# A change to a kernel

A Trainium2 kernel in raw Bass. Each change is traced through the code before it is run; then its result is given, and at the end why.

## The inputs

From the reference program:

~~~python
D_MODEL = 1024
BATCH = 1
SEQ = 2048
DEPTH = 2
N_A_LAYERS = DEPTH // 2
N_B_LAYERS = DEPTH - N_A_LAYERS
A_HEADS = 8
A_DK = 128
A_DV = 128
A_QK = A_HEADS * A_DK
A_V = A_HEADS * A_DV
A_CONV = 4
A_CONV_CH = 2 * A_QK + A_V
A_CHUNK = 64
A_IN = 2 * A_QK + 2 * A_V + 2 * A_HEADS
B_HEADS = 16
B_DH = 64
B_W = B_HEADS * B_DH
B_BLOCK = 128
B_IN = 2 * B_W
KV_IN = 2 * B_W + B_HEADS
NORM_EPS = 1e-6
kernel_name = "yoco_gdn_fox_sandwich_adaln"
_drawn_inputs = setup_inputs
def setup_inputs(seed: int = 0) -> dict:
    key = jax.random.key(seed)
    ks = iter(jax.random.split(key, 40))
    D = D_MODEL
    na, nb = N_A_LAYERS, N_B_LAYERS
    def nrm(shape, scale):
        return scale * jax.random.normal(next(ks), shape, jnp.float32)
    x = nrm((BATCH, SEQ, D), 1.0)
    c = nrm((BATCH, D), 1.0)
    a_mod_w = nrm((na, D, 3 * D), 0.5 * D ** -0.5)
    a_mod_b = nrm((na, 3 * D), 0.02)
    a_pre_g = 1.0 + nrm((na, D), 0.05)
    a_post_g = 1.0 + nrm((na, D), 0.05)
    a_w_in = nrm((na, D, A_IN), D ** -0.5)
    a_conv_w = nrm((na, A_CONV, A_CONV_CH), A_CONV ** -0.5)
    a_a_log = jnp.log(jax.random.uniform(next(ks), (na, A_HEADS), jnp.float32, 1.0, 16.0))
    dt = jnp.exp(jax.random.uniform(next(ks), (na, A_HEADS), jnp.float32, math.log(1e-3), math.log(0.1)))
    a_dt_bias = dt + jnp.log(-jnp.expm1(-dt))
    a_o_gain = 1.0 + nrm((na, A_DV), 0.05)
    a_w_out = nrm((na, A_V, D), A_V ** -0.5)
    kv_mod_w = nrm((D, 2 * D), 0.5 * D ** -0.5)
    kv_mod_b = nrm((2 * D,), 0.02)
    kv_norm_g = 1.0 + nrm((D,), 0.05)
    kv_w = jnp.concatenate([nrm((D, 2 * B_W), D ** -0.5), nrm((D, B_HEADS), 0.1 * D ** -0.5)], axis=1)
    kv_b_f = jax.random.uniform(next(ks), (B_HEADS,), jnp.float32, 1.0, 6.0)
    b_mod_w = nrm((nb, D, 3 * D), 0.5 * D ** -0.5)
    b_mod_b = nrm((nb, 3 * D), 0.02)
    b_pre_g = 1.0 + nrm((nb, D), 0.05)
    b_post_g = 1.0 + nrm((nb, D), 0.05)
    b_w_in = nrm((nb, D, B_IN), D ** -0.5)
    b_w_out = nrm((nb, B_W, D), B_W ** -0.5)
    return {"x": x, "c": c,
            "a_mod_w": a_mod_w, "a_mod_b": a_mod_b, "a_pre_g": a_pre_g, "a_post_g": a_post_g,
            "a_w_in": a_w_in, "a_conv_w": a_conv_w, "a_a_log": a_a_log, "a_dt_bias": a_dt_bias,
            "a_o_gain": a_o_gain, "a_w_out": a_w_out,
            "kv_mod_w": kv_mod_w, "kv_mod_b": kv_mod_b, "kv_norm_g": kv_norm_g, "kv_w": kv_w,
            "kv_b_f": kv_b_f,
            "b_mod_w": b_mod_w, "b_mod_b": b_mod_b, "b_pre_g": b_pre_g, "b_post_g": b_post_g,
            "b_w_in": b_w_in, "b_w_out": b_w_out}
def setup_inputs(seed=0):
    import zlib
    import numpy as np
    out = dict(_drawn_inputs(seed))
    spreads = {}
    factors = {'a_post_g': 3.306,
     'a_o_gain': 3.317,
     'kv_mod_b': 3.79,
     'kv_norm_g': 4.288,
     'b_mod_b': 2.873,
     'b_pre_g': 3.5,
     'b_post_g': 3.694}
    for name, (base, spread) in spreads.items():
        noise = np.random.default_rng([zlib.crc32(name.encode()), seed]).standard_normal(out[name].shape)
        drawn = base * np.exp(spread * noise) if base else spread * noise
        out[name] = __import__('jax').numpy.asarray(drawn.astype(out[name].dtype))
    for name, factor in factors.items():
        out[name] = (out[name] * factor).astype(out[name].dtype)
    return out
~~~

## The kernel

This version passes the check below. Parts that the changes do not touch are left out, as marked.

~~~python
# ... lines 1 to 3 stand in the diff
from concourse import mybir
F32 = mybir.dt.float32
F32R = mybir.dt.float32r
BF16 = mybir.dt.bfloat16
U8 = mybir.dt.uint8
ALU = mybir.AluOpType
ACT = mybir.ActivationFunctionType
AX = mybir.AxisListType
P = 128
D = 1024
KC = D // P
SEQ = 2048
BLK = 512
NB = SEQ // BLK
NT = SEQ // P
AH = 8
BH = 16
DH = 64
EPS = 1e-6
BIG = 1.0e30
class Stage:
# ... lines 25 to 33 left out
    def sb(self, name, shape, dt=F32):
        return self.ctx.enter_context(self.nc.sbuf_tensor(f"{self.name}_{name}", shape, dt))
    def ps(self, name, shape, dt=F32):
        return self.ctx.enter_context(self.nc.psum_tensor(f"{self.name}_{name}", shape, dt))
    def sem(self, name):
        self.sems.append(self.nc.alloc_semaphore(f"{self.name}_{name}"))
        return self.sems[-1]
    def pool_sem(self, name):
        return self.nc.alloc_semaphore(f"{self.name}_{name}")
# ... lines 43 to 46 left out
        self.eng, self.sem, self.base, self.n = eng, sem, 0, 0
# ... lines 48 to 52 left out
    def wait(self):
        self.eng.wait_ge(self.sem, self.base + self.n)
def make_identity(pool, ident, sem):
    pool.memset(ident, 0.0).then_inc(sem, 1)
# ... lines 57 to 59 left out
class Modulated:
    def __init__(self, st, s_xnT, s_mod, gain, shift_at, scale_at, scratch):
        self.st, self.nc = st, st.nc
# ... lines 63 to 74 left out
        for n, at in ((1, self.scale_at), (2, self.shift_at)):
# ... lines 76 to 87 left out
    def scale(self, act):
        a = self.nc.scalar
        act.wait_ge(self.cols_ok, 2)
        for m in range(NB * KC):
# ... lines 92 to 95 left out
            if m % 2 == 0:
                act.wait_ge(self.scaled, m + 1)
                a.activation(high, x, ACT.Copy).then_inc(self.rounded[0], 1)
    def make_columns(self, dve):
        v = self.nc.vector
        dve.wait_ge(self.cols_in, 48)
        v.tensor_scalar(self.cols[:, 1], self.cols[:, 1], 1.0, None, ALU.add).then_inc(self.cols_ok, 1)
        dve.wait_ge(self.cols_ok, 1)
        v.tensor_tensor(self.cols[:, 0], self.cols[:, 0], self.cols[:, 1], ALU.mult).then_inc(self.cols_ok, 1)
# ... lines 105 to 117 left out
        ins = nc.tensor.matmul(out, w_low[:, k], h_high[:, k], start=False, stop=k == KC - 1)
    return ins
class Mark:
    def __init__(self, st, name, per=1):
        self.sem, self.per = st.sem(name), per
    def done(self, ins):
        return ins.then_inc(self.sem, 1)
    def wait(self, eng, rnd, part=0):
        if rnd >= 0:
            eng.wait_ge(self.sem, rnd * self.per + part + 1)
HG = AH // 2
NC = SEQ // P
SB = 32
# ... lines 131 to 140 left out
def deltanet_projection(nc, x, c_cols, mods, s_mod, a_pre_g, a_w_in, a_conv_w, gate_cols, s_qkv, s_z, s_abT, s_G, s_cols, s_qh, s_PT, s_D,
                        s_X, s_B5, s_B6):
    QK, V = 2 * AH, AH
    QW, QS = D // 4, P // 4
    TILES = QK + 2 * V
    FIRST = QK + 2
# ... lines 147 to 153 left out
    with Stage(nc, "pa") as st:
# ... lines 155 to 163 left out
        ones, ident = st.sb("ones", [P, P]), st.sb("ident", [P, P])
        eps, lnscale, hcol = st.sb("eps", [P, 1]), st.sb("lnscale", [P, 1]), st.sb("hcol", [P, 3])
        gbuf = [st.sb(f"gb{s}", [P, AH, P]) for s in range(2)]
        PT = st.sb("PT", [P, AH, P])
        Bd, X, prod = st.sb("Bd", [P, SB, SB]), st.sb("X", [P, SB, SB]), st.sb("prod", [P, 15 * 16])
# ... lines 169 to 175 left out
        xs = [ybuf[:, 3:3 + D], ybuf[:, 3 + D:3 + 2 * D], flat_tile(gbuf[0]), flat_tile(gbuf[1]), flat_tile(PT), flat_tile(X),
# ... lines 177 to 187 left out
        convolved, silu_done, squared, summed, rooted, scaled = (Mark(st, n) for n in (
# ... lines 189 to 191 left out
        gates_dve, gates_act, turned, nn_ok, g_stored, cols_stored = (st.sem(n) for n in (
# ... lines 193 to 217 left out
        def _(sp):
# ... lines 219 to 321 left out
        def _(pool):
# ... lines 323 to 753 left out
class Event:
    def __init__(self, st, name, per=2, credit=0):
        self.sem, self.per, self.credit = st.sem(name), per, credit
    def wait(self, eng, rnd, part, back=0):
        value = rnd * self.per + (part + 1 + self.credit - back * self.per)
        assert not isinstance(value, int) or value > 0
        eng.wait_ge(self.sem, value)
    def done(self, ins):
        return ins.then_inc(self.sem, 1)
    def give_credit(self, eng):
        if self.credit:
            eng.sem_inc(self.sem, self.credit)
def delta_rule(nc, s_qkv, s_z, s_cols, s_qh, s_PT, s_X, s_B5, s_B6, o_gain, s_uT):
    C = P
    with Stage(nc, "dr") as st:
        cols = st.sb("cols", [P, 4, NC, AH])
        ident, ones = st.sb("ident", [P, P]), st.sb("ones", [P, P])
# ... lines 771 to 778 left out
        R, VN, S, sq, rt, U = (st.sb(n, [P, AH, C]) for n in ("R", "VN", "S", "sq", "rt", "U"))
# ... lines 780 to 790 left out
        ga_ok, u_ok = mark("ga_ok", 2), mark("u_ok", 2)
# ... lines 792 to 815 left out
            def store(c):
                for g in range(2):
                    u_ok.wait(sp, c, g)
                    sp.dma_start(s_uT[g * HG * P:(g + 1) * HG * P, c * C:(c + 1) * C].rearrange("(h p) s -> p h s", p=P),
                                 U[:, group(g)]).then_inc(stored[g], 16)
# ... lines 821 to 1004 left out
            def normalize(c):
                for g in range(2):
                    root_ok.wait(dve, c, g)
                    ga_ok.wait(dve, c, g)
                    u_ok.done(v.tensor_tensor(flat(U, g), flat(U, g), flat(rt, g), ALU.mult))
# ... lines 1010 to 1029 left out
            def gate(c, g):
                sq_ok.wait(dve, c, g)
                dve.wait_ge(q_in[c % 2], 48 * (c // 2 + 1))
                if c:
                    dve.wait_ge(stored[g], 16 * c)
                ga_ok.done(stt(flat(U, g), psO[:, g], gain[:, 0:1], flat(z[c % 2], g), ALU.mult, ALU.mult))
# ... lines 1036 to 1143 left out
def output_projection(nc, name, s_uT, w_out, s_mod, gate_at, post_g, x, x_out, s_xnT):
    WS = 4
    with Stage(nc, name) as st:
        ident, eps = st.sb("ident", [P, P]), st.sb("eps", [P, 1])
        w_high, w_low = st.sb("w_high", [P, KC, D], F32R), st.sb("w_low", [P, KC, D], F32R)
        wraw = st.sb("wraw", [P, WS, D])
        gate, post = st.sb("gate", [P, D]), st.sb("post", [P, D])
# ... lines 1151 to 1155 left out
        y, turned = st.ps("y", [P, 2, D]), st.ps("turned", [P, 2, D])
# ... lines 1157 to 1162 left out
        ev = lambda n, per=1, credit=0: Event(st, n, per, credit)
        u_split, y_ok, r_ok, out_ok = ev("u_split"), ev("y_ok", credit=2), ev("r_ok"), ev("out_ok", credit=2)
        r2_ok, xn_ok, turned_ok, xT_ok = ev("r2_ok"), ev("xn_ok"), ev("turned_ok", credit=2), ev("xT_ok", credit=2)
# ... lines 1166 to 1173 left out
        def _(pool):
# ... lines 1175 to 1193 left out
        def _(sp):
# ... lines 1195 to 1201 left out
            def store(c, i, s, last):
                out_ok.wait(sp, c, 0)
                sp.sem_inc(sp_passed, 1)
                sp.dma_start(x_out[bass.ds(c * P, P), :], xo[:, s]).then_inc(x_stored[s], 16)
                if s_xnT is not None:
                    xT_ok.wait(sp, c, 0)
                    sp.sem_inc(sp_passed, 1)
                    sp.dma_start(s_xnT.rearrange("(k p) t -> p k t", p=P)[:, :, bass.ds(c * P, P)],
                                 xT[:, s].rearrange("p (k t) -> p k t", k=KC)).then_inc(t_stored[s], 16)
# ... lines 1211 to 1215 left out
        def project(pe, c, s, first=False):
# ... lines 1217 to 1228 left out
        def _(pe):
            project(pe, 0, 0, True)
            pe.wait_ge(ident_ok, 3)
            def body(c, i, s, last):
                if not (last and s == 1):
                    project(pe, c + 1, 1 - s)
                if s_xnT is not None:
                    xn_ok.wait(pe, c, 0)
                    xT_ok.wait(pe, c, 0, back=2)
                    for k in range(KC):
                        ins = nc.tensor.transpose(turned[:, s, k * P:(k + 1) * P], xn[:, s, k * P:(k + 1) * P], ident[:, :])
                    turned_ok.done(ins)
            loop(pe, 0, body)
        @block.vector
        def _(dve):
# ... lines 1244 to 1262 left out
            def body(c, i, s, last):
# ... lines 1264 to 1289 left out
        def _(act):
# ... lines 1291 to 1297 left out
            per = 5 if s_xnT is not None else 2
# ... lines 1299 to 1304 left out
            def body(c, i, s, last):
                per = 2 if s_xnT is None else 4
                steps.restart(c * per)
                y_ok.wait(act, c, 0)
                out_ok.wait(act, c, 0, back=2)
                root(y[:, s], s, r_ok, c)
                if s_xnT is not None:
                    out_ok.wait(act, c, 0)
                    turned_ok.wait(act, c, 0, back=2)
                    root(xo[:, s], 2 + s, r2_ok, c)
            loop(act, 0, body)
def plain_projection(nc, name, s_xnT, s_mod, gain, shift_at, scale_at, w, first_scale, s_split, second, s_second,
# ... lines 1317 to 1322 left out
    with Stage(nc, name) as st:
# ... lines 1324 to 1329 left out
        bias, ones = st.sb("bias", [BH, 1]), st.sb("ones", [BH, 1])
        ident = st.sb("ident", [P, P])
        y, turned = st.ps("y", [P, NB, BLK]), st.ps("turned", [P, NB, BLK])
        w_first, w_in, g_in = (st.pool_sem(n) for n in ("w_first", "w_in", "g_in"))
        ident_ok, w_split = st.sem("ident_ok"), st.sem("w_split")
        bank_full, bank_free, turned_ok, copied = (st.sem(n) for n in ("bank_full", "bank_free", "turned_ok", "copied"))
# ... lines 1336 to 1343 left out
        def _(pool):
# ... lines 1345 to 1355 left out
        def _(sp):
# ... lines 1357 to 1361 left out
            for T in range(HALF):
                sp.wait_ge(parts_ok, T + 3)
                for a in range(2):
                    for low in range(2):
                        at = (2 * T + a) * P + (1 - low) * DH
                        sp.dma_start(s_split[at:at + DH, :], parts[a * DH:(a + 1) * DH, low].bitcast(F32)).then_inc(p_stored, 16)
# ... lines 1368 to 1397 left out
        def turn(pe, T):
# ... lines 1399 to 1404 left out
            ins.then_inc(turned_ok, 1)
        @block.tensor
        def _(pe):
# ... lines 1408 to 1425 left out
        def copy_turned(dve, T):
            i = T - HALF
            dve.wait_ge(turned_ok, i + 1)
            dve.wait_ge(stored[i % 2], 16 * (i // 2) + 16)
            dve.wait_ge(p_stored, 64 * (HALF + 1))
            nc.vector.tensor_copy(parts[:, i % 2].bitcast(F32), turned[:, :].rearrange("p a b -> p (a b)")).then_inc(copied, 1)
        @block.vector
        def _(dve):
            v = nc.vector
            dve.sem_inc(bank_free, NB)
            dve.sem_inc(parts_ok, 2)
# ... lines 1437 to 1457 left out
            for T in range(HALF, TILES):
# ... lines 1459 to 1469 left out
                if finish and T == HALF + 1:
                    dve.wait_ge(raw_in, 16)
                    v.memset(ones[:, :], 1.0).then_inc(gates_ok, 1)
                    v.scalar_tensor_tensor(e, x, -1.0, x, ALU.mult, ALU.max).then_inc(abs_ok, 1)
                if finish and T == HALF + 4:
# ... lines 1475 to 1479 left out
                    v.tensor_tensor_scan(x, ones[:, 0:1].to_broadcast([BH, SEQ]), e, 0.0, ALU.mult, ALU.add).then_inc(gates_ok, 1)
# ... lines 1481 to 1487 left out
        def _(act):
            a = nc.scalar
            def evacuate(T, slot, func, scale, rows=P, **more):
                for n in range(NB):
                    act.wait_ge(bank_full, T * NB + (n + 1))
                    a.activation(obuf[0:rows, slot, n * BLK:(n + 1) * BLK], y[0:rows, n], func, scale=scale, **more)\
                     .then_inc(bank_free, 1)
            h.scale(act)
            act.wait_ge(h.made, NB * KC)
            with act.Fori(0, HALF // 2) as i:
                for t in range(2):
                    act.wait_ge(parts_ok, i * 2 + (t + 1))
                    evacuate(i * 2 + t, t, ACT.Copy, first_scale)
            for T in range(HALF, TILES):
                i = T - HALF
                act.wait_ge(parts_ok, min(T, HALF + 1) + 1)
                if by_token and i >= 2:
                    act.wait_ge(turned_ok, i - 1)
                if not by_token:
                    act.wait_ge(stored[T % 2], 16 * (i // 2) + 16)
                evacuate(T, T % 2, ACT.Copy if by_token else ACT.Silu, 1.0)
                if finish and T == HALF + 2:
                    act.wait_ge(abs_ok, 1)
                    a.activation(e, e, ACT.Exp, scale=-1.0).then_inc(act_step, 1)
                    act.wait_ge(act_step, 1)
                    a.activation(e, e, ACT.Ln, bias=1.0).then_inc(act_step, 1)
            if gates:
                act.wait_ge(turned_ok, HALF - 1)
                act.wait_ge(g_in, 32)
                evacuate(TILES, 0, ACT.Identity, 1.0, BH, bias=bias[:, :])
# ... lines 1518 to 1837 stand in the diff
def build(nc, a, out):
    dram = lambda name, shape, dt=F32: nc.dram_tensor(name, shape, dt).ap()
    s_mod = dram("s_mod", (1, 8 * D))
    mods = [(w, b, j) for w, b in ((a["a_mod_w"][0], a["a_mod_b"][0]), (a["kv_mod_w"], a["kv_mod_b"]), (a["b_mod_w"][0], a["b_mod_b"][0]))
            for j in range(w.shape[1] // D)]
    s_qkv, s_z = dram("s_qkv", (NC, P, 3 * AH, P)), dram("s_z", (NC, P, AH, P))
    s_abT, s_G, s_cols = dram("s_abT", (2 * AH, SEQ)), dram("s_G", (NC, AH, P)), dram("s_cols", (P, 4, NC * AH))
    s_qh, s_PT = dram("s_qh", (NC, P, AH, P)), dram("s_PT", (NC, P, AH, P))
    s_D, s_X = dram("s_D", (NC // 4, 4, 4, AH, SB, SB)), dram("s_X", (4, SB, NC, AH, SB))
    s_B5, s_B6 = dram("s_B5", (2, SB, NC, AH, SB)), dram("s_B6", (DH, NC, AH, DH))
    s_uT = dram("s_uT", (D, SEQ))
# ... lines 1849 to 1851 left out
    s_x1, s_xnT1 = dram("s_x1", (SEQ, D)), dram("s_xnT", (D, SEQ))
    output_projection(nc, "oa", s_uT, a["a_w_out"][0], s_mod, 2 * D, a["a_post_g"], a["x"][0], s_x1, s_xnT1)
    s_K, s_V = dram("s_K", (BH * P, SEQ)), dram("s_V", (SEQ, D))
    s_F_raw, s_F = dram("s_F_raw", (BH, SEQ)), dram("s_Fp", (BH, 2, SEQ))
    plain_projection(nc, "pk", s_xnT1, s_mod, a["kv_norm_cols"], 3 * D, 4 * D, a["kv_w"], 1.0, s_K, "by token", s_V,
                     gates=(a["kv_b_f_col"], s_F_raw))
    s_Q, s_ZT = dram("s_Q", (BH * P, SEQ)), dram("s_ZT", (D, SEQ))
    plain_projection(nc, "pb", s_xnT1, s_mod, a["b_pre_cols"], 5 * D, 6 * D, a["b_w_in"][0], DH ** -0.5, s_Q, "silu", s_ZT,
                     finish=(s_F_raw, s_F))
    s_u2T = dram("s_u2T", (D, SEQ))
    nc.disable_value_cache = True
    attention(nc, s_K, s_F, s_V, s_Q, s_ZT, s_u2T)
    nc.disable_value_cache = False
    output_projection(nc, "ob", s_u2T, a["b_w_out"][0], s_mod, 7 * D, a["b_post_g"], s_x1, out[0], None)
# ... lines 1866 to 1878 left out
    for name, of in (("c_cols", "c"), ("a_pre_cols", "a_pre_g"), ("kv_norm_cols", "kv_norm_g"), ("b_pre_cols", "b_pre_g")):
        give(name, np.asarray(inputs[of]).reshape(KC, P).T)
    for name, of in (("o_gain_col", "a_o_gain"), ("kv_b_f_col", "kv_b_f")):
# ... lines 1882 to 1887 left out
~~~

## The check

Each version is built for the chip and then run in the instruction-level simulator with its race detector on. The run must end, and the outputs must be finite and agree with the reference within bounds. A version can fail by a data race, a semaphore race, a deadlock, NaN or inf, wrong values, a read of memory that it has not written, or a refusal by the build. The simulator fills memory that was never written with NaN and refuses most reads of bytes that still belong to an earlier tile. The race detector takes semaphore waits and drains, with what follows from them, as order. Queue order serves between TensorE's matmuls and transposes, except in the row-tile case below; on another engine it does not order a compute instruction's write after an earlier compute instruction's read, whatever the distance. It also counts as data races, when nothing orders them, two engines on one PSUM bank and 32-partition quadrant, reads included; two matmuls from different row tiles of one tiling mode into one bank and quadrant; and two Pool instructions in which different Q7 cores both read or both write the same 16 partitions, the cores being counted from each operand's start partition. A wait on an engine's compute instruction covers its earlier compute instructions. Most reads of SBUF or PSUM bytes last written under another tensor's name are refused, padding included.

## Change 1, to the kernel above

~~~diff
--- before.py
+++ after.py
@@ -1,3 +1,4 @@
+import itertools
 import math
 from contextlib import ExitStack
 import concourse.bass as bass
@@ -1518,320 +1519,330 @@
 def attention(nc, s_K, s_Fp, s_V, s_Q, s_ZT, s_u2T):
     PAIRS = BH // 2
     NQ = BLK // P
-    MAIN = [(qb, kb) for qb in reversed(range(NB)) for kb in range(NQ * (qb + 1))]
-    MAXI = [(qb, h, sub, grp) for qb in range(NB) for h in range(2) for sub in range(NQ) for grp in range(qb + 1)]
-    STEPS, MAXS = len(MAIN), len(MAXI)
-    ENDS = [j for j in range(STEPS) if j == STEPS - 1 or MAIN[j][0] != MAIN[j + 1][0]]
-    ON_POOL = [(j, h) for j in range(STEPS) for h in range(2) if MAIN[j][0] and MAIN[j][1] % 2]
-    ON_DVE = [(j, h) for j in range(STEPS) for h in range(2) if (j, h) not in ON_POOL]
-    MAX_START, MAX_END = 6, STEPS - 6
+    UNITS = [(p, qb) for p in range(PAIRS) for qb in (range(NB) if p == 0 else reversed(range(NB)))]
+    START = [0]
+    for _, qb in UNITS:
+        START.append(START[-1] + 2 * (qb + 1))
+    ROUNDS = START[-1]
+    UNIT_OF = [u for u in range(len(UNITS)) for _ in range(START[u], START[u + 1])]
+    ITEMS = [(u, h, sub, grp) for u, (_, qb) in enumerate(UNITS) for h in range(2) for sub in range(NQ) for grp in range(qb + 1)]
+    FIRST = 2 * NQ
+    ITEM_END = [2 * NQ * sum(qb + 1 for _, qb in UNITS[:u + 1]) for u in range(len(UNITS))]
+    ROUGHS, DONE = [], FIRST
+    for R in range(ROUNDS):
+        due = [(ITEM_END[u] - DONE, max(START[u] - 4, 0)) for u in range(1, len(UNITS)) if ITEM_END[u] > DONE]
+        take = max([-(-n // (d - R + 1)) for n, d in due if d >= R], default=0)
+        ROUGHS.append(range(DONE, DONE + take))
+        DONE += take
+    TURN = {u: 1 + next(R for R in range(ROUNDS) if ITEM_END[u] - 1 in ROUGHS[R]) for u in range(1, len(UNITS))}
+    ADDS = [1 if R == START[UNIT_OF[R]] and UNITS[UNIT_OF[R]][1] else 2 for R in range(ROUNDS)]
+    ADDED = list(itertools.accumulate(ADDS))
     with Stage(nc, "at") as st:
         K1, Q1, K2, Q2 = ([st.sb(f"{n}{s}", [P, 2, SEQ], F32R) for s in range(2)] for n in ("K1", "Q1", "K2", "Q2"))
         V = [st.sb(f"V{s}", [P, NT, P]) for s in range(2)]
         Z = [st.sb(f"Z{s}", [P, SEQ]) for s in range(2)]
         ident, ident_b, ones = st.sb("ident", [P, P]), st.sb("ident_b", [P, P], BF16), st.sb("ones", [P, DH])
         mask_q, mask_k = st.sb("mask_q", [P, P], BF16), st.sb("mask_k", [P, P], BF16)
-        probs = st.sb("probs", [P, 3, 2, BLK])
-        sum_v, sum_g = st.sb("sum_v", [P, 2, 2, BLK]), st.sb("sum_g", [P, 2, BLK])
-        partial = st.sb("partial", [P, 2, NT, NB])
-        top = st.sb("top", [P, 2 * NT])
-        minus_top = st.sb("minus_top", [2 * NT, P], F32R)
-        inv, u = st.sb("inv", [P, BLK]), st.sb("u", [P, 2, BLK])
-        logits, rough = st.ps("logits", [P, 2, BLK]), st.ps("rough", [P, 2, BLK])
-        o = st.ps("o", [P, 2, BLK])
-        total, top_turned = st.ps("total", [P, BLK]), st.ps("top_turned", [P, BLK])
+        probs = st.sb("probs", [P, 2, 2, 2, BLK])
+        sum_v, sum_g = st.sb("sum_v", [P, 2, BLK]), st.sb("sum_g", [P, 2, BLK])
+        partial = st.sb("partial", [P, 2, 2 * NQ, NB])
+        top = st.sb("top", [P, 2, 2 * NQ])
+        minus_top = st.sb("minus_top", [2 * NQ, P], F32R)
+        inv, u_buf = st.sb("inv", [P, 2, BLK]), st.sb("u", [P, 2, BLK])
+        logits, rough = st.ps("logits", [P, 3, BLK]), st.ps("rough", [P, 3, BLK])
+        o, total = st.ps("o", [P, BLK]), st.ps("total", [P, BLK])
         one_in, two_in = ([[st.sem(f"{n}{s}{b}") for b in range(NB)] for s in range(2)] for n in ("one_in", "two_in"))
         u_stored = [st.sem(f"u_stored{s}") for s in range(2)]
-        top_in = st.pool_sem("top_in")
-        consts = st.sem("consts")
-        rows_set = [st.sem(f"rows_set{s}") for s in range(2)]
-        ev = lambda n, per, credit=0: Event(st, n, per, credit)
-        logits_ok, probs_ok, pv_ok = ev("logits_ok", 2 * STEPS), ev("probs_ok", 2 * STEPS, 2), ev("pv_ok", STEPS, 3)
-        v_summed, g_summed = ev("v_summed", len(ON_DVE), 6), ev("g_summed", len(ON_POOL))
-        joined, total_ok = ev("joined", 2 * (NB - 1), 2), ev("total_ok", NB, 2)
-        logged, inv_ok = ev("logged", NB), ev("inv_ok", NB)
-        rough_ok, reduced = ev("rough_ok", MAXS), ev("reduced", MAXS, 2)
-        top_ok, top_turned_ok, minus_ok = ev("top_ok", 1, 1), ev("top_turned_ok", 1), ev("minus_ok", 1, 1)
-        gated, u_ok = ev("gated", NB, 2), ev("u_ok", NB, 1)
+        top_in = st.sem("top_in")
+        bits_set, masks_set, consts = st.sem("bits_set"), st.sem("masks_set"), st.sem("consts")
+        rows_k, rows_q, rows_next = st.sem("rows_k"), st.sem("rows_q"), st.sem("rows_next")
+        logits_ok, probs_ok, pv_ok, v_summed, g_summed, total_ok, logged, inv_ok, gated, u_ok = (Mark(st, n) for n in (
+            "logits_ok", "probs_ok", "pv_ok", "v_summed", "g_summed", "total_ok", "logged", "inv_ok", "gated", "u_ok"))
+        rough_ok, reduced, top_ok, turned_ok, minus_ok = (Mark(st, n) for n in (
+            "rough_ok", "reduced", "top_ok", "turned_ok", "minus_ok"))
         block = st.block()
         ONE, TWO = 3 * 16, 5 * 16
-        def over_pairs(body):
-            for p in range(PAIRS):
-                body(p, p // 2, p % 2, p < PAIRS - 1)
-        def late(j, lag):
-            return [m for m, end in enumerate(ENDS) if end + lag == j]
-        def width_from(j):
-            qb, kb = MAIN[j]
-            return max(0, kb - qb * NQ) * P
+        def ended(R, lag):
+            return [u for u in range(len(UNITS)) if START[u + 1] + lag == R]
+        def turned_in(R):
+            return [u for u in TURN if TURN[u] == R]
+        def tiles(R):
+            r = R - START[UNIT_OF[R]]
+            qb = UNITS[UNIT_OF[R]][1]
+            return [(t, 2 * r + t, max(0, 2 * r + t - qb * NQ) * P) for t in range(2)]
+        def columns(n):
+            return slice(n * BLK, (n + 1) * BLK)
         @block.gpsimd
         def _(pool):
             g = nc.gpsimd
-            g.memset(ident[:, :], 0.0)
+            g.memset(K1[0][DH:DH + 3, :, 0:BLK].bitcast(F32), 1.0).then_inc(rows_k, 1)
+            pool.wait_ge(rows_k, 1)
             g.memset(ident_b[:, :], 0.0)
             g.memset(mask_q[:, :], 0.0)
-            g.memset(mask_k[:, :], 0.0)
-            g.memset(ones[:, :], 1.0)
-            g.memset(partial[:, :, :, :], -BIG).then_inc(consts, 1)
-            pool.wait_ge(consts, 1)
+            g.memset(mask_k[:, :], 0.0).then_inc(bits_set, 1)
             sel = lambda x, fill, op, step, mult: g.affine_select(
                 out=x[:, :], in_=x[:, :], compare_op=op, fill=fill, base=0, pattern=[[step, P]], channel_multiplier=mult)
-            sel(ident, 1.0, ALU.not_equal, -1, 1)
+            pool.wait_ge(bits_set, 1)
             sel(ident_b, 1.0, ALU.not_equal, -1, 1)
             sel(mask_q, -BIG, ALU.is_ge, -1, 1)
-            sel(mask_k, -BIG, ALU.is_ge, 1, -1).then_inc(consts, 1)
-            pool.wait_ge(consts, 2)
+            sel(mask_k, -BIG, ALU.is_ge, 1, -1).then_inc(masks_set, 1)
+            pool.wait_ge(masks_set, 1)
+            g.memset(K1[0][DH:DH + 3, :, BLK:SEQ].bitcast(F32), 1.0).then_inc(rows_k, 1)
+            pool.wait_ge(rows_k, 2)
+            g.memset(ones[:, :], 1.0)
+            g.memset(ident[:, :], 0.0).then_inc(bits_set, 1)
+            pool.wait_ge(bits_set, 2)
+            sel(ident, 1.0, ALU.not_equal, -1, 1).then_inc(consts, 1)
+            pool.wait_ge(consts, 1)
             for x in (K1, Q1):
-                g.memset(x[1][DH:DH + 3].bitcast(F32), 1.0).then_inc(rows_set[1], 1)
-            pool.wait_ge(rows_set[1], 2)
-            for e in (probs_ok, pv_ok, v_summed, joined, total_ok, reduced, top_ok, minus_ok, gated, u_ok):
-                e.give_credit(pool)
-            for s in range(2):
-                pool.sem_inc(u_stored[s], 16)
-            def place(p, s):
-                minus_ok.wait(pool, p, 0)
-                for h in range(2):
-                    pool.dma_start(Q1[s][DH + 2:DH + 3, h].bitcast(F32), minus_top[h * NT:(h + 1) * NT].bitcast(F32))\
-                        .then_inc(top_in, 16)
-            def body(p, i, s, more):
-                for j in range(STEPS):
-                    qb, kb = MAIN[j]
-                    m = NB - 1 - qb
-                    for h in range(2):
-                        if (j, h) in ON_POOL:
-                            at = ON_POOL.index((j, h))
-                            off = width_from(j)
-                            probs_ok.wait(pool, p, 2 * j + h)
-                            x = probs[:, j % 3, h, off:BLK]
-                            if kb == 1:
-                                joined.wait(pool, p, 2 * m + h - 2)
-                                ins = g.tensor_copy(sum_g[:, h], x)
-                            else:
-                                g_summed.wait(pool, p, at - 2)
-                                ins = g.tensor_tensor(sum_g[:, h, off:BLK], sum_g[:, h, off:BLK], x, ALU.add)
-                            g_summed.done(ins)
-                    if more and j == MAX_END + 3:
-                        place(p + 1, 1 - s)
-            place(0, 0)
-            over_pairs(body)
+                g.memset(x[1][DH:DH + 3].bitcast(F32), 1.0).then_inc(rows_next, 1)
+            pool.wait_ge(rows_next, 2)
+            def add_up(R):
+                u, n = UNIT_OF[R], ADDED[R] - ADDS[R]
+                (_, _, off_a), (_, _, off_b) = tiles(R)
+                xs, to = probs[:, R % 2, :, 1], sum_g[:, u % 2]
+                if R == START[u]:
+                    total_ok.wait(pool, u - 2)
+                    if off_b:
+                        probs_ok.wait(pool, 4 * R + 1)
+                        g_summed.done(g.tensor_copy(to[:, 0:off_b], xs[:, 0, 0:off_b]))
+                    probs_ok.wait(pool, 4 * R + 3)
+                    g_summed.done(g.tensor_tensor(to[:, off_b:BLK], xs[:, 0, off_b:BLK], xs[:, 1, off_b:BLK], ALU.add))
+                else:
+                    for t, off in ((0, off_a), (1, off_b)):
+                        probs_ok.wait(pool, 4 * R + 2 * t + 1)
+                        g_summed.wait(pool, n + t - 1)
+                        g_summed.done(g.tensor_tensor(to[:, off:BLK], to[:, off:BLK], xs[:, t, off:BLK], ALU.add))
+            def normalize(u):
+                inv_ok.wait(pool, u)
+                gated.wait(pool, u)
+                u_ok.done(g.tensor_tensor(u_buf[:, u % 2], u_buf[:, u % 2], inv[:, u % 2], ALU.mult))
+            for R in range(ROUNDS + 3):
+                for u in ended(R, 2):
+                    normalize(u)
+                if R < ROUNDS:
+                    add_up(R)
         def sources(p, n):
-            return [x[bass.ds(p * (2 * P), 2 * P), n * BLK:(n + 1) * BLK].rearrange("(h w d) t -> w d h t", h=2, w=2)
-                    for x in (s_K, s_Q)]
-        def load_one(sp, p, s, n):
-            at = slice(n * BLK, (n + 1) * BLK)
+            return [x[p * 2 * P:(p + 1) * 2 * P, columns(n)].rearrange("(h w d) t -> w d h t", h=2, w=2) for x in (s_K, s_Q)]
+        def load_one(sp, p, n):
             for to, of in zip((K1, Q1), sources(p, n)):
-                sp.dma_start(to[s][0:DH, :, at].bitcast(F32), of[1]).then_inc(one_in[s][n], 16)
-        def load_gates(sp, p, s, n):
-            at = slice(n * BLK, (n + 1) * BLK)
-            sp.dma_start(K1[s][DH:DH + 2, :, at].bitcast(F32), s_Fp[bass.ds(p * 2, 2), :, at].rearrange("h w t -> w h t"))\
-              .then_inc(one_in[s][n], 16)
-        def load_two(sp, p, s, n):
-            at = slice(n * BLK, (n + 1) * BLK)
-            pair = bass.ds(p * (2 * P), 2 * P)
+                sp.dma_start(to[p % 2][0:DH, :, columns(n)].bitcast(F32), of[1]).then_inc(one_in[p % 2][n], 16)
+        def load_gates(sp, p, n):
+            sp.dma_start(K1[p % 2][DH:DH + 2, :, columns(n)].bitcast(F32), s_Fp[p * 2:p * 2 + 2, :, columns(n)].rearrange("h w t -> w h t"))\
+              .then_inc(one_in[p % 2][n], 16)
+        def load_two(sp, p, n):
+            s, at, pair = p % 2, columns(n), slice(p * 2 * P, (p + 1) * 2 * P)
             queries = sources(p, n)[1]
             for to, of in ((K2[s][:, :, at].bitcast(F32), s_K[pair, at].rearrange("(h p) t -> p h t", p=P)),
                            (Q2[s][0:DH, :, at].bitcast(F32), queries[1]), (Q2[s][DH:P, :, at].bitcast(F32), queries[0]),
-                           (V[s][:, n * NQ:(n + 1) * NQ], s_V[at, bass.ds(p * P, P)].rearrange("(k t) d -> t k d", t=P)),
-                           (Z[s][:, at], s_ZT[bass.ds(p * P, P), at])):
+                           (V[s][:, n * NQ:(n + 1) * NQ], s_V[at, p * P:(p + 1) * P].rearrange("(k t) d -> t k d", t=P)),
+                           (Z[s][:, at], s_ZT[p * P:(p + 1) * P, at])):
                 sp.dma_start(to, of).then_inc(two_in[s][n], 16)
         @block.sync
         def _(sp):
+            for n in range(NB):
+                load_one(sp, 0, n)
+                if n < 2:
+                    sp.wait_ge(rows_k, n + 1)
+                load_gates(sp, 0, n)
+                if n:
+                    load_two(sp, 0, n - 1)
+            load_two(sp, 0, NB - 1)
+            for n in range(NB):
+                load_one(sp, 1, n)
+            sp.wait_ge(rows_next, 2)
+            for n in range(NB):
+                load_gates(sp, 1, n)
+            for n in range(NB):
+                load_two(sp, 1, n)
+            for u, (p, qb) in enumerate(UNITS):
+                fetch = [] if p + 2 >= PAIRS else [qb] if p else reversed(range(NB)) if qb == NB - 1 else []
+                for n in fetch:
+                    gated.wait(sp, u)
+                    for part in (load_one, load_gates, load_two):
+                        part(sp, p + 2, n)
+                u_ok.wait(sp, u)
+                sp.dma_start(s_u2T[p * P:(p + 1) * P, columns(qb)], u_buf[:, u % 2]).then_inc(u_stored[u % 2], 16)
             for s in range(2):
-                for n in range(NB):
-                    load_one(sp, s, s, n)
-                sp.wait_ge(rows_set[s], 2)
-                for n in range(NB):
-                    load_gates(sp, s, s, n)
-                for n in range(NB):
-                    load_two(sp, s, s, n)
-            def store(p, s, load_next):
-                for m, n in enumerate(reversed(range(NB))):
-                    if load_next:
-                        gated.wait(sp, p, m)
-                        for part in (load_one, load_gates, load_two):
-                            part(sp, p + 2, s, n)
-                    u_ok.wait(sp, p, m)
-                    sp.dma_start(s_u2T[bass.ds(p * P, P), n * BLK:(n + 1) * BLK], u[:, m % 2]).then_inc(u_stored[m % 2], 16)
-            for p in range(PAIRS):
-                store(p, p % 2, p < PAIRS - 2)
-            for s in range(2):
-                sp.wait_ge(u_stored[s], 16 * (PAIRS * NB // 2 + 1))
-        def max_steps(j):
-            span = MAX_END - MAX_START
-            return range((j - MAX_START) * MAXS // span, (j + 1 - MAX_START) * MAXS // span) if MAX_START <= j < MAX_END else ()
-        def rough_bank(j, alone):
-            return (logits if alone and j % 4 >= 2 else rough)[:, j % 2]
-        def rough_logits(pe, p, i, s, j, alone=False):
-            qb, h, sub, grp = MAXI[j]
-            if j == 0 or qb != MAXI[j - 1][0]:
-                pe.wait_ge(one_in[s][qb], i * ONE + ONE)
-            width = BLK if grp < qb else (sub + 1) * P
-            q_at = slice(qb * BLK + sub * P, qb * BLK + (sub + 1) * P)
-            reduced.wait(pe, p, max(j - 4, -2) if alone else j - 2)
-            bank = rough_bank(j, alone)
-            ins = nc.tensor.matmul(bank[:, 0:width], Q1[s][0:DH + 2, h, q_at],
-                                   K1[s][0:DH + 2, h, grp * BLK:grp * BLK + width], start=True, stop=grp < qb)
-            if grp == qb:
-                ins = nc.tensor.matmul(bank[:, sub * P:width], ident_b[:, :], mask_q[:, :], start=False, stop=True)
-            rough_ok.done(ins)
-        def reduce(dve, p, j, alone=False):
-            qb, h, sub, grp = MAXI[j]
-            width = BLK if grp < qb else (sub + 1) * P
-            if j == 0:
-                top_ok.wait(dve, p, -1)
-            rough_ok.wait(dve, p, j)
-            reduced.done(nc.vector.tensor_reduce(partial[:, h, qb * NQ + sub, grp:grp + 1], rough_bank(j, alone)[:, 0:width],
-                                                 AX.X, ALU.max))
-            if j == MAXS - 1:
-                reduced.wait(dve, p, j)
-                minus_ok.wait(dve, p, -1)
-                top_ok.done(nc.vector.tensor_reduce(top[:, :], partial[:, :, :, :].rearrange("p h t g -> p (h t) g"),
-                                                    AX.X, ALU.max))
-        def turn_top(pe, p):
-            top_ok.wait(pe, p, 0)
-            minus_ok.wait(pe, p, -1)
-            top_turned_ok.done(nc.tensor.transpose(top_turned[0:2 * NT, 0:P], top[:, :], ident[:, :]))
-        def negate_top(act, p):
-            top_turned_ok.wait(act, p, 0)
-            minus_ok.done(nc.scalar.activation(minus_top[:, :], top_turned[0:2 * NT, 0:P], ACT.Copy, scale=-1.0))
-        def exact_logits(pe, p, j, h, s):
-            qb, kb = MAIN[j]
-            off = width_from(j)
-            q_at, k_at = slice(qb * BLK + off, (qb + 1) * BLK), slice(kb * P, (kb + 1) * P)
-            probs_ok.wait(pe, p, 2 * j + h - 2)
-            out = logits[:, h, off:BLK]
-            nc.tensor.matmul(out, K1[s][0:DH + 3, h, k_at], Q1[s][0:DH + 3, h, q_at], start=True, stop=False)
-            if kb >= qb * NQ:
-                nc.tensor.matmul(logits[:, h, off:off + P], ident_b[:, :], mask_k[:, :], start=False, stop=False)
-            logits_ok.done(nc.tensor.matmul(out, K2[s][:, h, k_at], Q2[s][:, h, q_at], start=False, stop=True))
-        def sum_values(pe, p, j, s):
-            qb, kb = MAIN[j]
-            m = NB - 1 - qb
-            off = width_from(j)
-            if kb == 0:
-                gated.wait(pe, p, m - 2)
-            probs_ok.wait(pe, p, 2 * j + 1)
-            for h in range(2):
-                at = slice(h * DH, (h + 1) * DH)
-                ins = nc.tensor.matmul(o[at, m % 2, off:BLK], V[s][:, kb, at], probs[:, j % 3, h, off:BLK],
-                                       start=kb == 0, stop=kb == NQ * (qb + 1) - 1)
-            pv_ok.done(ins)
-        def sum_tiles(pe, p, m):
-            if m < NB - 1:
-                joined.wait(pe, p, 2 * m + 1)
-            else:
-                v_summed.wait(pe, p, len(ON_DVE) - 1)
-            if m:
-                inv_ok.wait(pe, p, m - 1)
-            for h in range(2):
-                ins = nc.tensor.matmul(total[h * DH:(h + 1) * DH], ones[:, :], sum_v[:, m % 2, h], start=True, stop=True)
-            total_ok.done(ins)
+                sp.wait_ge(u_stored[s], 16 * (len(UNITS) // 2))
         @block.tensor
         def _(pe):
-            pe.wait_ge(consts, 2)
-            for j in range(MAXS):
-                rough_logits(pe, 0, 0, 0, j, True)
-            turn_top(pe, 0)
-            def body(p, i, s, more):
-                for n in range(NB):
-                    pe.wait_ge(two_in[s][n], i * TWO + TWO)
-                pe.wait_ge(top_in, p * 32 + 32)
-                for j in range(STEPS + 3):
-                    roughs = list(max_steps(j)) if more else []
+            def rough_logits(j):
+                u, h, sub, grp = ITEMS[j]
+                p, qb = UNITS[u]
+                if j == 0 or ITEMS[j - 1][0] != u:
+                    for n in range(qb + 1):
+                        pe.wait_ge(one_in[p % 2][n], (p // 2 + 1) * ONE)
+                width = BLK if grp < qb else (sub + 1) * P
+                q_at = slice(qb * BLK + sub * P, qb * BLK + (sub + 1) * P)
+                reduced.wait(pe, j - 3)
+                bank = rough[:, j % 3]
+                ins = nc.tensor.matmul(bank[:, 0:width], Q1[p % 2][0:DH + 2, h, q_at],
+                                       K1[p % 2][0:DH + 2, h, grp * BLK:grp * BLK + width], start=True, stop=grp < qb)
+                if grp == qb:
+                    ins = nc.tensor.matmul(bank[:, sub * P:width], ident_b[:, :], mask_q[:, :], start=False, stop=True)
+                rough_ok.done(ins)
+            def exact_logits(R, t, kb, off, h):
+                p, qb = UNITS[UNIT_OF[R]]
+                l, s = 4 * R + 2 * t + h, p % 2
+                q_at, k_at = slice(qb * BLK + off, (qb + 1) * BLK), slice(kb * P, (kb + 1) * P)
+                probs_ok.wait(pe, l - 3)
+                out = logits[:, l % 3, off:BLK]
+                nc.tensor.matmul(out, K1[s][0:DH + 3, h, k_at], Q1[s][0:DH + 3, h, q_at], start=True, stop=False)
+                if kb >= qb * NQ:
+                    nc.tensor.matmul(logits[:, l % 3, off:off + P], ident_b[:, :], mask_k[:, :], start=False, stop=False)
+                logits_ok.done(nc.tensor.matmul(out, K2[s][:, h, k_at], Q2[s][:, h, q_at], start=False, stop=True))
+            def sum_values(R):
+                u = UNIT_OF[R]
+                p, qb = UNITS[u]
+                if R == START[u]:
+                    gated.wait(pe, u - 1)
+                probs_ok.wait(pe, 4 * R + 3)
+                for t, kb, off in tiles(R):
                     for h in range(2):
-                        if j < STEPS:
-                            exact_logits(pe, p, j, h, s)
-                        for r in roughs[h:h + 1]:
-                            rough_logits(pe, p + 1, i + s, 1 - s, r)
-                    if 1 <= j <= STEPS:
-                        sum_values(pe, p, j - 1, s)
-                    for r in roughs[2:]:
-                        rough_logits(pe, p + 1, i + s, 1 - s, r)
-                    for m in late(j, 3):
-                        sum_tiles(pe, p, m)
-                    if more and j == MAX_END + 1:
-                        turn_top(pe, p + 1)
-            over_pairs(body)
+                        at = slice(h * DH, (h + 1) * DH)
+                        ins = nc.tensor.matmul(o[at, off:BLK], V[p % 2][:, kb, at], probs[:, R % 2, t, h, off:BLK],
+                                               start=kb == 0, stop=kb == NQ * (qb + 1) - 1)
+                pv_ok.done(ins)
+            def free_total(u, turned):
+                logged.wait(pe, u)
+                minus_ok.wait(pe, turned)
+            def sum_tiles(u, turned):
+                v_summed.wait(pe, ADDED[START[u + 1] - 1] - 1)
+                g_summed.wait(pe, ADDED[START[u + 1] - 1] - 1)
+                free_total(u - 1, turned)
+                for h, x in enumerate((sum_v, sum_g)):
+                    ins = nc.tensor.matmul(total[h * DH:(h + 1) * DH], ones[:, :], x[:, u % 2], start=True, stop=True)
+                total_ok.done(ins)
+            def turn_top(u, summed):
+                top_ok.wait(pe, u)
+                free_total(summed, u - 1)
+                turned_ok.done(nc.tensor.transpose(total[0:2 * NQ, 0:P], top[:, u % 2], ident[:, :]))
+            pe.wait_ge(masks_set, 1)
+            pe.wait_ge(rows_q, 1)
+            for j in range(FIRST):
+                rough_logits(j)
+            pe.wait_ge(consts, 1)
+            turn_top(0, -1)
+            turned, summed = 0, -1
+            for R in range(ROUNDS + 2):
+                if R < ROUNDS:
+                    u, items = UNIT_OF[R], ROUGHS[R]
+                    p, qb = UNITS[u]
+                    if R == START[u]:
+                        for n in range(qb + 1):
+                            pe.wait_ge(two_in[p % 2][n], (p // 2 + 1) * TWO)
+                        pe.wait_ge(top_in, 32 * (u + 1))
+                    part = -(-len(items) // 4)
+                    for t, kb, off in tiles(R):
+                        for h in range(2):
+                            exact_logits(R, t, kb, off, h)
+                            for j in items[(2 * t + h) * part:(2 * t + h + 1) * part]:
+                                if j == FIRST:
+                                    pe.wait_ge(rows_q, 2)
+                                rough_logits(j)
+                for summed in ended(R, 1):
+                    sum_tiles(summed, turned)
+                if 1 <= R <= ROUNDS:
+                    sum_values(R - 1)
+                for turned in turned_in(R):
+                    turn_top(turned, summed)
         @block.vector
         def _(dve):
             v = nc.vector
-            for x in (K1, Q1):
-                v.memset(x[0][DH:DH + 3].bitcast(F32), 1.0).then_inc(rows_set[0], 1)
-            dve.wait_ge(consts, 2)
-            for j in range(MAXS):
-                reduce(dve, 0, j, True)
-            def add_up(p, j, h):
-                qb, kb = MAIN[j]
-                m, off, at = NB - 1 - qb, width_from(j), ON_DVE.index((j, h))
-                probs_ok.wait(dve, p, 2 * j + h)
-                x, to = probs[:, j % 3, h, off:BLK], sum_v[:, m % 2, h, off:BLK]
-                if kb == 0:
-                    total_ok.wait(dve, p, m - 2)
-                    ins = v.tensor_copy(to, x)
-                else:
-                    v_summed.wait(dve, p, at - 2)
-                    ins = v.tensor_tensor(to, to, x, ALU.add)
-                v_summed.done(ins)
-            def join(p, m):
-                for h in range(2):
-                    g_summed.wait(dve, p, max(n for n, (j, hh) in enumerate(ON_POOL) if hh == h and MAIN[j][0] == NB - 1 - m))
-                    v_summed.wait(dve, p, max(n for n, (j, hh) in enumerate(ON_DVE) if hh == h and MAIN[j][0] == NB - 1 - m))
-                    joined.done(v.tensor_tensor(sum_v[:, m % 2, h], sum_v[:, m % 2, h], sum_g[:, h], ALU.add))
-            def gate(p, i, s, m):
-                n = NB - 1 - m
-                pv_ok.wait(dve, p, ENDS[m])
-                dve.wait_ge(two_in[s][n], i * TWO + TWO)
-                dve.wait_ge(u_stored[m % 2], p * (16 * NB // 2) + 16 * (m // 2 + 1))
-                gated.done(v.tensor_tensor(u[:, m % 2], o[:, m % 2], Z[s][:, n * BLK:(n + 1) * BLK], ALU.mult))
-            def normalize(p, m):
-                inv_ok.wait(dve, p, m)
-                gated.wait(dve, p, m)
-                u_ok.done(v.tensor_tensor(u[:, m % 2], u[:, m % 2], inv[:, :], ALU.mult))
-            def body(p, i, s, more):
-                for j in range(STEPS + 5):
-                    roughs = list(max_steps(j)) if more else []
-                    for r in roughs[:2]:
-                        reduce(dve, p + 1, r)
-                    for h in range(2):
-                        if (j, h) in ON_DVE:
-                            add_up(p, j, h)
-                    for r in roughs[2:]:
-                        reduce(dve, p + 1, r)
-                    for m in late(j, 1):
-                        if m < NB - 1:
-                            join(p, m)
-                    for m in late(j, 2):
-                        gate(p, i, s, m)
-                    for m in late(j, 4):
-                        normalize(p, m)
-            over_pairs(body)
+            v.memset(Q1[0][DH:DH + 3, :, 0:BLK].bitcast(F32), 1.0).then_inc(rows_q, 1)
+            v.memset(Q1[0][DH:DH + 3, :, BLK:SEQ].bitcast(F32), 1.0).then_inc(rows_q, 1)
+            def reduce(j):
+                u, h, sub, grp = ITEMS[j]
+                qb = UNITS[u][1]
+                width = BLK if grp < qb else (sub + 1) * P
+                if j == 0 or ITEMS[j - 1][0] != u:
+                    top_ok.wait(dve, u - 2)
+                rough_ok.wait(dve, j)
+                reduced.done(v.tensor_reduce(partial[:, u % 2, h * NQ + sub, grp:grp + 1], rough[:, j % 3, 0:width], AX.X, ALU.max))
+                if j == ITEM_END[u] - 1:
+                    reduced.wait(dve, j)
+                    turned_ok.wait(dve, u - 2)
+                    top_ok.done(v.tensor_reduce(top[:, u % 2], partial[:, u % 2, :, 0:qb + 1], AX.X, ALU.max))
+            def first_two(R):
+                u = UNIT_OF[R]
+                off = tiles(R)[1][2]
+                xs, to = probs[:, R % 2, :, 0], sum_v[:, u % 2]
+                total_ok.wait(dve, u - 2)
+                if off:
+                    probs_ok.wait(dve, 4 * R)
+                    v_summed.done(v.tensor_copy(to[:, 0:off], xs[:, 0, 0:off]))
+                probs_ok.wait(dve, 4 * R + 2)
+                v_summed.done(v.tensor_tensor(to[:, off:BLK], xs[:, 0, off:BLK], xs[:, 1, off:BLK], ALU.add))
+            def add_up(R, t):
+                u, n = UNIT_OF[R], ADDED[R] - ADDS[R]
+                off = tiles(R)[t][2]
+                probs_ok.wait(dve, 4 * R + 2 * t)
+                v_summed.wait(dve, n + t - 1)
+                to = sum_v[:, u % 2, off:BLK]
+                v_summed.done(v.tensor_tensor(to, to, probs[:, R % 2, t, 0, off:BLK], ALU.add))
+            def gate(u):
+                p, qb = UNITS[u]
+                pv_ok.wait(dve, START[u + 1] - 1)
+                dve.wait_ge(two_in[p % 2][qb], (p // 2 + 1) * TWO)
+                if u >= 2:
+                    dve.wait_ge(u_stored[u % 2], 16 * (u // 2))
+                gated.done(v.tensor_tensor(u_buf[:, u % 2], o[:, :], Z[p % 2][:, columns(qb)], ALU.mult))
+            for j in range(FIRST):
+                reduce(j)
+            for R in range(ROUNDS + 2):
+                for u in ended(R, 1):
+                    gate(u)
+                if R < ROUNDS:
+                    items, first = ROUGHS[R], R == START[UNIT_OF[R]]
+                    half = 2 * -(-len(items) // 4)
+                    for j in items[:half]:
+                        reduce(j)
+                    if not first:
+                        add_up(R, 0)
+                    for j in items[half:]:
+                        reduce(j)
+                    if first:
+                        first_two(R)
+                    else:
+                        add_up(R, 1)
         @block.scalar
         def _(act):
+            a = nc.scalar
             act.preload_act_table_set("natural_log_exp_and_others")
-            negate_top(act, 0)
-            def summed(p, j, h):
-                if (j % STEPS, h) in ON_POOL:
-                    g_summed.wait(act, p, ON_POOL.index((j, h)))
-                else:
-                    v_summed.wait(act, p, ON_DVE.index((j % STEPS, h)) - (len(ON_DVE) if j < 0 else 0))
-            def body(p, i, s, more):
-                for j in range(STEPS + 4):
-                    if j < STEPS:
-                        off = width_from(j)
+            def place_top(u):
+                p, qb = UNITS[u]
+                if u:
+                    act.wait_ge(top_in, 32 * u)
+                turned_ok.wait(act, u)
+                minus_ok.done(a.activation(minus_top[:, :], total[0:2 * NQ, 0:P], ACT.Copy, scale=-1.0))
+                minus_ok.wait(act, u)
+                for h in range(2):
+                    act.dma_start(Q1[p % 2][DH + 2:DH + 3, h, columns(qb)].bitcast(F32), minus_top[h * NQ:(h + 1) * NQ].bitcast(F32))\
+                       .then_inc(top_in, 16)
+            def invert(u):
+                total_ok.wait(act, u)
+                u_ok.wait(act, u - 2)
+                logged.done(a.activation(inv[:, u % 2], total[:, :], ACT.Ln))
+                logged.wait(act, u)
+                inv_ok.done(a.activation(inv[:, u % 2], inv[:, u % 2], ACT.Exp, scale=-1.0))
+            act.wait_ge(rows_q, 2)
+            place_top(0)
+            for R in range(ROUNDS + 2):
+                if R < ROUNDS:
+                    if R >= 2:
+                        pv_ok.wait(act, R - 2)
+                        v_summed.wait(act, ADDED[R - 2] - 1)
+                        g_summed.wait(act, ADDED[R - 2] - 1)
+                    for t, _, off in tiles(R):
                         for h in range(2):
-                            logits_ok.wait(act, p, 2 * j + h)
-                            pv_ok.wait(act, p, j - 3)
-                            summed(p, j - 3, h)
-                            probs_ok.done(nc.scalar.activation(probs[:, j % 3, h, off:BLK], logits[:, h, off:BLK], ACT.Exp))
-                    for m in late(j, 3):
-                        total_ok.wait(act, p, m)
-                        u_ok.wait(act, p, m - 1)
-                        logged.done(nc.scalar.activation(inv[:, :], total[:, :], ACT.Ln))
-                        logged.wait(act, p, m)
-                        inv_ok.done(nc.scalar.activation(inv[:, :], inv[:, :], ACT.Exp, scale=-1.0))
-                    if more and j == MAX_END + 1:
-                        act.wait_ge(top_in, p * 32 + 32)
-                        negate_top(act, p + 1)
-            over_pairs(body)
+                            l = 4 * R + 2 * t + h
+                            logits_ok.wait(act, l)
+                            probs_ok.done(a.activation(probs[:, R % 2, t, h, off:BLK], logits[:, l % 3, off:BLK], ACT.Exp))
+                for u in ended(R, 1):
+                    invert(u)
+                for u in turned_in(R):
+                    place_top(u)
 _INS = ["x", "c", "a_mod_w", "a_mod_b", "a_pre_g", "a_post_g", "a_w_in", "a_conv_w", "a_a_log", "a_dt_bias",
         "a_o_gain", "a_w_out", "kv_mod_w", "kv_mod_b", "kv_norm_g", "kv_w", "kv_b_f",
         "b_mod_w", "b_mod_b", "b_pre_g", "b_post_g", "b_w_in", "b_w_out"]
~~~

### Trace

**Step 1. Hunks.** `import itertools` is added. In `attention`:
- Python schedules replace MAIN/MAXI: UNITS, START, ITEMS, ROUGHS, TURN, ADDED.
- Buffers change: `probs` [P,2,2,2,BLK], `sum_v` and `sum_g` [P,2,BLK], smaller `partial`, `top` and `minus_top`, double `inv`.
- PSUM is now `logits` 3, `rough` 3, `o` 1, `total` 1.
- Event becomes Mark without credit, and `top_in` becomes `st.sem`.
- Pool: row memsets in two pieces, head 1's sums, `normalize`. SP: load order and stores.
- PE, DVE and ACT loops are rewritten by round. ACT now issues the `top_in` DMAs.

**Step 2. Schedule.** UNITS has 32 entries: pair 0 takes qb 0,1,2,3 and the others 3,2,1,0. START = 0,2,6,12,20,28,34,38,40,..., with ROUNDS = 160. ITEM_END = 8,24,48,80,112,136,152,160,192. DONE starts at 8. At R=0 unit 1 needs 16 by d=0, so take=16. R=1 and R=2 take 12 each, giving 48. R=3 to 8 take 6,6,5,5,5,5, giving 80. From then on the demand is 4 per round (u=4: 32/8; u=8: 112/28). TURN[1]=1, TURN[2]=3, TURN[3]=9 and TURN[4]=17, each before its START. All 640 items are issued by R=148, so every unit gets a TURN.

**Step 3. Space and banks.** K/Q take 8×16384 = 131072 bytes, V and Z 32768, constants 1536, `probs` 16384, the sums 8192, `partial`, `top` and `minus_top` 832, `inv` and `u` 8192: 198976 bytes. About 208 KiB is usable, so roughly 14 KB remains. PSUM uses exactly 3+3+1+1 = 8 banks.

**Step 4. Startup rows.** Could a Pool memset from partition 64 clash with one from 0 on another Q7 core? `pool.wait_ge(rows_k, 1)`, `masks_set`, `rows_k, 2`, `consts, 1` and `rows_next, 2` separate each change of start partition. `load_gates(0, n)` overwrites K1 rows 64 and 65 after `rows_k` reaches n+1 for n=0,1; later n follow 2. K1 row 66 reaches PE through Pool, SP, the gate DMA and `one_in` = 48. Q1[0] has `rows_q` 1 for item 0 and 2 at `j == FIRST`. Q1[1] comes through `rows_next`, the gate loads and `one_in[1]`. ACT waits `rows_q, 2` before its first DMA into row 66. `ones` and `ident` are covered by `consts, 1`. All rows have an ordered writer.

**Step 5. Rough maxima.** Bank j%3 is reused after `reduced.wait(pe, j - 3)`. Columns 0:width are all written: the first matmul spans width, the mask adds on the diagonal 128. `partial[:, u % 2, h*NQ+sub, grp]` is filled for grp 0..qb, and the final reduce reads exactly `0:qb + 1`, so the lost -BIG fill leaves no unwritten byte. Reuse by u waits `top_ok` u-2; `top` waits `turned_ok` u-2; the final reduce waits `reduced` j.

**Step 6. The shared `total` bank.** Can a transpose overwrite sums that ACT has yet to read? At R=3 PE does `sum_tiles(0, 1)`, waiting `minus_ok` 1, then `turn_top(2, 0)`, waiting `logged` 0 and `minus_ok` 1. ACT in round 3 runs `invert(0)` then `place_top(2)`, the same order. `logged` rises only after the sole PSUM read of Ln; Exp reads SBUF. Later rounds carry `summed` and `turned` forward when a list is empty. No overwrite and no cycle here.

**Step 7. Placing tops.** The [128,8] `top` turns into `total[0:8, 0:128]`; partitions h*4..h*4+3 flatten to 512 queries of block qb in the right order. `minus_ok.wait(act, u)` precedes the DMAs, and `top_in` ≥ 32u precedes rewriting `minus_top`. That wait also means unit u+1 cannot fill PE's threshold 32(u+1), so two DMAs sharing the semaphore cause no ambiguity. Overwriting pair p's row for p+2 is behind `turned_ok`, a PE instruction that followed p's exact matmuls.

**Step 8. Reloading slots.** Pair 0 ascends, so early reload would be fatal; `fetch` reloads only at qb == 3, after gated(3). Later pairs descend: after qb is gated, remaining units touch blocks below qb, and their rough reads are bounded likewise. `gated` waits `pv_ok` of the last round, which covers earlier PE reads of K, Q and V. Counts are 3 and 5 DMAs, matching ONE and TWO. Would PE ask for a slot too early? Unit 8's roughs start at R=29, with gated(3) due in round 21. Unit 12's start at item 240, R=49, with gated(7) due in round 41. The spacing repeats every 20 rounds, so no cycle appears.

**Step 9. Probabilities and sums.** Logit bank l%3 waits `probs_ok` l-3. ACT rewrites `probs[R%2]` after `pv_ok`, `v_summed` and `g_summed` of R-2. Qb=0, R=0: columns 0:128 copied, 128:512 added, two dones, ADDS=2. R=1 uses offsets 256 and 384, waiting indices 1 and 2, the right predecessors. R=2: both offsets 0, one done. The last round (unit 31, qb 0) again has offsets 256 and 384. Stale columns below an offset are never read. `sum_v` and `sum_g` reuse waits `total_ok` u-2.

**Step 10. Interleaving.** Could DVE's `add_up(R, 0)` between reduces block PE? PE issues logits 4R before any rough of R, and ACT needs only R-2 sums and `pv_ok` R-2, issued in PE round R-1. Two quarters of roughs match DVE's first `half`. In a first round DVE reduces everything before `first_two`; PE's exact (1,1) needs only probs 4R, not a current DVE sum. At a unit boundary gate(u) needs `pv_ok` issued in the previous PE round, and PE's `sum_values` waits for it afterwards. The order closes.

**Step 11. Ends of units.** `inv[u%2]` waits `u_ok` u-2. Pool's `normalize` has SBUF operands only and waits `inv_ok` and `gated`. Gate u waits `u_stored` 16*(u//2): u=2 waits 16, the store of 0. Pool's range reaches round 162, the others 161, enough for unit 31. Each `u_stored` ends at 256 = 16*16. The o matmuls start with kb=0 over all 512 columns, the heads in different quadrants.

**Step 12. Weighing.** No fault appeared. The riskiest new access is the alternation of sums and transposes in `total`, closed by `free_total`; next is the in-place slot reload, closed by `gated.wait(sp, u)` with the descending qb order. The code inside Stage is left out, so semaphore clearing at its end cannot be checked. The forecast is a pass.

Verdict before the run: it passes the check (chance of passing: 88 in 100).

### Result

The version passed the check. It also gave the right result on a Trainium2 chip.

## Why change 1 passed

A near version failed with a data race:

~~~text
RaceCondition: Serialization hazard (Pool instruction with Q7 core 0 writing SBUF partitions 64-79 then Pool instruction with Q7 core 4 writing SBUF partitions 64-79): the earlier instruction is Pool instruction #388 and engine Pool is only synchronized with Pool instructions through #387 when the current instruction issues; two Q7 cores both reading, or both writing, the same 16 SBUF partitions at the same time can corrupt data and hang the Pool engine (seen on trn2 hardware). Make the Pool engine wait for the earlier instruction's completion before it issues the current one.
Earlier instruction:
[cut]
~~~

From that version to this one:

~~~diff
--- before.py
+++ after.py
@@ -1577,4 +1577,5 @@
             g = nc.gpsimd
             g.memset(K1[0][DH:DH + 3, :, 0:BLK].bitcast(F32), 1.0).then_inc(rows_k, 1)
+            pool.wait_ge(rows_k, 1)
             g.memset(ident_b[:, :], 0.0)
             g.memset(mask_q[:, :], 0.0)
@@ -1586,11 +1587,15 @@
             sel(mask_q, -BIG, ALU.is_ge, -1, 1)
             sel(mask_k, -BIG, ALU.is_ge, 1, -1).then_inc(masks_set, 1)
+            pool.wait_ge(masks_set, 1)
             g.memset(K1[0][DH:DH + 3, :, BLK:SEQ].bitcast(F32), 1.0).then_inc(rows_k, 1)
+            pool.wait_ge(rows_k, 2)
             g.memset(ones[:, :], 1.0)
             g.memset(ident[:, :], 0.0).then_inc(bits_set, 1)
             pool.wait_ge(bits_set, 2)
             sel(ident, 1.0, ALU.not_equal, -1, 1).then_inc(consts, 1)
+            pool.wait_ge(consts, 1)
             for x in (K1, Q1):
                 g.memset(x[1][DH:DH + 3].bitcast(F32), 1.0).then_inc(rows_next, 1)
+            pool.wait_ge(rows_next, 2)
             def add_up(R):
                 u, n = UNIT_OF[R], ADDED[R] - ADDS[R]
~~~

The place that could most easily have broken is the Pool setup. It alternates memsets that start at partition `DH` = 64 with instructions that start at 0. Q7 cores are counted from the operand's start. So `g.memset(K1[0][DH:DH + 3, :, 0:BLK]...)` puts core 0 on partitions 64-79, while a 128-partition memset such as `ident_b` puts core 4 there. Program order does not hold the second core back. The message states the rule: Pool must wait for the earlier instruction's completion.

The near version lacked that wait and failed with core 0, then core 4, both writing 64-79. The pair is likely the first K1 memset and `g.memset(ident_b[:, :], 0.0)`, since the message is cut before it names the instructions. Here `pool.wait_ge(rows_k, 1)` separates them.

The other added waits guard the later switches: `masks_set, 1` before the second K1 memset, `rows_k, 2` before `ones`, `consts, 1` before the `rows_next` memsets, and `rows_next, 2` before `add_up`. Removing any one of these alone is not run.

Elsewhere, `free_total` orders the alternating uses of `total`. `gated.wait(sp, u)`, with descending blocks, orders the slot reload.

The trace in hindsight. Step 4 decided it. It asked whether a Pool memset from partition 64 could clash with one from 0, and named the waits that separate them, though step 12 ranked `total` as the riskiest place.

Step 2 is false in "From then on the demand is 4 per round" and "All 640 items are issued by R=148". The rate is 4 from R=9 to R=136, which gives 592 items. With no later pair it is 3 for R=137 to 148 (628) and 2 for R=149 to 154 (640). TURN[31] is 155, still before START[31] = 158, so the conclusion stands.

The pass settles step 12's doubt about semaphore clearing in the left-out Stage code, as far as this check goes.

To carry over. When Pool setup mixes operands that start at partition 64 with operands that start at 0, map each instruction's Q7 cores from its start partition. Check that Pool waits for completion wherever different cores would write the same 16 partitions.
